# Low parts of the FFN steps' weight pieces: all made on the Pool engine, with the counts, the Pool loop and the Vector form sums adapted

A Trainium2 kernel in raw Bass, reviewed for correctness before it was run.

## The reference

~~~python
import math
import jax, jax.numpy as jnp
from jax import lax
import numpy as np
D_MODEL = 2048
BATCH = 1
SEQ = 256
DEPTH = 1
MIX_WIDTH = D_MODEL
DIFF_WIDTH = MIX_WIDTH // 2
MLA_WIDTH = MIX_WIDTH - DIFF_WIDTH
DH_DIFF = 64
DV_DIFF = 2 * DH_DIFF
H_DIFF = DIFF_WIDTH // DV_DIFF
QK_NOPE = 128
QK_ROPE = 64
QK_HEAD = QK_NOPE + QK_ROPE
V_MLA = 128
H_MLA = MLA_WIDTH // V_MLA
Q_LORA = 512
KV_LORA = 256
ROPE_THETA = 10000.0
D_FF = ((8 * D_MODEL + 3 * 256 - 1) // (3 * 256)) * 256
REL_BUCKETS = 32
REL_MAX_DIST = 128
Q_BLOCK = 128
EPS = 1e-6
Q_DIFF_COLS = H_DIFF * 2 * DH_DIFF
K_DIFF_COLS = H_DIFF * 2 * DH_DIFF
V_DIFF_COLS = H_DIFF * DV_DIFF
IN_COLS = Q_DIFF_COLS + K_DIFF_COLS + V_DIFF_COLS + Q_LORA + KV_LORA + QK_ROPE
def rms_norm(x, g):
    xf = x.astype(jnp.float32)
    y = xf * lax.rsqrt(jnp.mean(xf * xf, axis=-1, keepdims=True) + EPS)
    return (y * g.astype(jnp.float32)).astype(x.dtype)
def t5_bucket(rel):
    nb = REL_BUCKETS // 2
    max_exact = nb // 2
    base = jnp.where(rel > 0, nb, 0)
    n = jnp.abs(rel)
    nf = jnp.maximum(n, 1).astype(jnp.float32)
    large = max_exact + (jnp.log(nf / max_exact) / math.log(REL_MAX_DIST / max_exact)
                         * (nb - max_exact)).astype(jnp.int32)
    large = jnp.minimum(large, nb - 1)
    return base + jnp.where(n < max_exact, n, large)
def rope_tables(seq):
    pos = jnp.arange(seq, dtype=jnp.float32)
    inv = 1.0 / (ROPE_THETA ** (jnp.arange(0, QK_ROPE, 2, dtype=jnp.float32) / QK_ROPE))
    ang = pos[:, None] * inv[None, :]
    return jnp.cos(ang)[:, None, :], jnp.sin(ang)[:, None, :]
def rope_tail(x, cos, sin):
    nope, pe = x[..., :QK_NOPE], x[..., QK_NOPE:]
    half = QK_ROPE // 2
    x1, x2 = pe[..., :half], pe[..., half:]
    c, s = cos.astype(x.dtype), sin.astype(x.dtype)
    return jnp.concatenate([nope, x1 * c - x2 * s, x2 * c + x1 * s], axis=-1)
def to_blocks(t):
    b, s = t.shape[:2]
    return jnp.moveaxis(t.reshape(b, s // Q_BLOCK, Q_BLOCK, *t.shape[2:]), 1, 0)
def from_blocks(t):
    t = jnp.moveaxis(t, 0, 1)
    return t.reshape(t.shape[0], t.shape[1] * t.shape[2], *t.shape[3:])
def differential_attention(q, k, v, lam, rel_bias):
    s = q.shape[1]
    scale = DH_DIFF ** -0.5
    k_pos = jnp.arange(s, dtype=jnp.int32)
    lam32 = lam.astype(jnp.float32)
    def block(args):
        q_blk, i = args
        logits = jnp.einsum('bqhcd,bkhcd->bchqk', q_blk, k).astype(jnp.float32) * scale
        q_pos = i * Q_BLOCK + jnp.arange(Q_BLOCK, dtype=jnp.int32)
        bias = rel_bias[t5_bucket(k_pos[None, :] - q_pos[:, None])]
        logits = logits + jnp.transpose(bias, (2, 0, 1)).astype(jnp.float32)
        p = jax.nn.softmax(logits, axis=-1)
        a = (p[:, 0] - lam32 * p[:, 1]).astype(v.dtype)
        return jnp.einsum('bhqk,bkhe->bqhe', a, v)
    out = lax.map(block, (to_blocks(q), jnp.arange(s // Q_BLOCK, dtype=jnp.int32)))
    return from_blocks(out)
def latent_attention(q, k, v):
    scale = QK_HEAD ** -0.5
    def block(q_blk):
        logits = jnp.einsum('bqhd,bkhd->bhqk', q_blk, k).astype(jnp.float32) * scale
        p = jax.nn.softmax(logits, axis=-1).astype(v.dtype)
        return jnp.einsum('bhqk,bkhd->bqhd', p, v)
    return from_blocks(lax.map(block, to_blocks(q)))
def first_inputs(seed: int = 0) -> dict:
    key = jax.random.key(seed)
    ks = jax.random.split(key, 24)
    f32 = jnp.float32
    L = DEPTH
    def w(k, shape, fan_in, scale=1.0):
        return jax.random.normal(k, shape, f32) * (scale * fan_in ** -0.5)
    def gain(k, shape):
        return 1.0 + 0.02 * jax.random.normal(k, shape, f32)
    return {
        "x": jax.random.normal(ks[0], (BATCH, SEQ, D_MODEL), f32),
        "c": jax.random.normal(ks[1], (BATCH, D_MODEL), f32),
        "rel_bias": 0.5 * jax.random.normal(ks[2], (REL_BUCKETS, H_DIFF), f32),
        "w_ada": w(ks[3], (L, D_MODEL, 6 * D_MODEL), D_MODEL, 0.5),
        "b_ada": 0.1 * jax.random.normal(ks[4], (L, 6 * D_MODEL), f32),
        "g_norm1": gain(ks[5], (L, D_MODEL)),
        "w_in": w(ks[6], (L, D_MODEL, IN_COLS), D_MODEL),
        "g_q_diff": gain(ks[7], (L, DH_DIFF)),
        "g_k_diff": gain(ks[8], (L, DH_DIFF)),
        "lambda_vecs": 0.1 * jax.random.normal(ks[9], (L, 4, DH_DIFF), f32),
        "g_subln": gain(ks[10], (L, DV_DIFF)),
        "g_q_a": gain(ks[11], (L, Q_LORA)),
        "w_q_b": w(ks[12], (L, Q_LORA, H_MLA * QK_HEAD), Q_LORA),
        "g_kv_a": gain(ks[13], (L, KV_LORA)),
        "w_kv_b": w(ks[14], (L, KV_LORA, H_MLA * (QK_NOPE + V_MLA)), KV_LORA),
        "g_q_mla": gain(ks[15], (L, QK_HEAD)),
        "g_k_mla": gain(ks[16], (L, QK_HEAD)),
        "w_out": w(ks[17], (L, MIX_WIDTH, D_MODEL), MIX_WIDTH),
        "g_norm2": gain(ks[18], (L, D_MODEL)),
        "w_gate": w(ks[19], (L, D_MODEL, D_FF), D_MODEL),
        "w_up": w(ks[20], (L, D_MODEL, D_FF), D_MODEL),
        "w_down": w(ks[21], (L, D_FF, D_MODEL), D_FF),
    }
def first_block(x, c, rel_bias, w_ada, b_ada, g_norm1, w_in, g_q_diff, g_k_diff, lambda_vecs,
              g_subln, g_q_a, w_q_b, g_kv_a, w_kv_b, g_q_mla, g_k_mla, w_out,
              g_norm2, w_gate, w_up, w_down):
    b, s, _ = x.shape
    cos, sin = rope_tables(s)
    c_act = jax.nn.silu(c)
    for l in range(DEPTH):
        lambda_init = 0.8 - 0.6 * math.exp(-0.3 * l)
        mod = c_act @ w_ada[l] + b_ada[l]
        sh1, sc1, gt1, sh2, sc2, gt2 = [m[:, None, :] for m in jnp.split(mod, 6, axis=-1)]
        h = rms_norm(x, g_norm1[l]) * (1 + sc1) + sh1
        proj = h @ w_in[l]
        o = 0
        q_d = proj[..., o:o + Q_DIFF_COLS].reshape(b, s, H_DIFF, 2, DH_DIFF); o += Q_DIFF_COLS
        k_d = proj[..., o:o + K_DIFF_COLS].reshape(b, s, H_DIFF, 2, DH_DIFF); o += K_DIFF_COLS
        v_d = proj[..., o:o + V_DIFF_COLS].reshape(b, s, H_DIFF, DV_DIFF); o += V_DIFF_COLS
        cq = proj[..., o:o + Q_LORA]; o += Q_LORA
        ckv = proj[..., o:o + KV_LORA]; o += KV_LORA
        k_pe = proj[..., o:o + QK_ROPE]
        lv = lambda_vecs[l]
        lam = (jnp.exp(jnp.sum(lv[0] * lv[1])) - jnp.exp(jnp.sum(lv[2] * lv[3]))
               + lambda_init)
        q_d = rms_norm(q_d, g_q_diff[l])
        k_d = rms_norm(k_d, g_k_diff[l])
        a_out = differential_attention(q_d, k_d, v_d, lam, rel_bias)
        a_out = (rms_norm(a_out, g_subln[l]) * (1.0 - lambda_init)).reshape(b, s, DIFF_WIDTH)
        q_m = (rms_norm(cq, g_q_a[l]) @ w_q_b[l]).reshape(b, s, H_MLA, QK_HEAD)
        kv = (rms_norm(ckv, g_kv_a[l]) @ w_kv_b[l]).reshape(b, s, H_MLA, QK_NOPE + V_MLA)
        k_nope, v_m = kv[..., :QK_NOPE], kv[..., QK_NOPE:]
        k_m = jnp.concatenate(
            [k_nope, jnp.broadcast_to(k_pe[:, :, None, :], (b, s, H_MLA, QK_ROPE))], axis=-1)
        q_m = rope_tail(rms_norm(q_m, g_q_mla[l]), cos, sin)
        k_m = rope_tail(rms_norm(k_m, g_k_mla[l]), cos, sin)
        b_out = latent_attention(q_m, k_m, v_m).reshape(b, s, MLA_WIDTH)
        mix = jnp.concatenate([a_out, b_out], axis=-1) @ w_out[l]
        x = x + gt1 * mix
        h2 = rms_norm(x, g_norm2[l]) * (1 + sc2) + sh2
        ffn = (jax.nn.silu(h2 @ w_gate[l]) * (h2 @ w_up[l])) @ w_down[l]
        x = x + gt2 * ffn
    return x
MIX_WIDTH_2 = D_MODEL
GROUP_WIDTH = MIX_WIDTH_2 // 4
HEAD_DIM = 128
N_HEADS_PER_MIXER = GROUP_WIDTH // HEAD_DIM
CHUNK = 128
SHORT_CONV = 3
CONFORMER_CONV = 31
POOL_WINDOWS = (2, 4, 8, 16)
POOL_GROUP = GROUP_WIDTH // len(POOL_WINDOWS)
D_FF_2 = ((8 * D_MODEL // 3 + 255) // 256) * 256
PLE_DIM = 256
A_COLS = 2 * GROUP_WIDTH
B_COLS = 3 * GROUP_WIDTH
C_COLS = 2 * GROUP_WIDTH
D_COLS = GROUP_WIDTH
IN_COLS_2 = A_COLS + B_COLS + C_COLS + D_COLS
def _rms(x, g):
    xf = x.astype(jnp.float32)
    y = xf * lax.rsqrt(jnp.mean(xf * xf, axis=-1, keepdims=True) + EPS)
    return (y * g.astype(jnp.float32)).astype(x.dtype)
def _ln(x, g, b):
    xf = x.astype(jnp.float32)
    mu = jnp.mean(xf, axis=-1, keepdims=True)
    xc = xf - mu
    var = jnp.mean(xc * xc, axis=-1, keepdims=True)
    y = xc * lax.rsqrt(var + EPS) * g.astype(jnp.float32) + b.astype(jnp.float32)
    return y.astype(x.dtype)
def _causal_dwconv(x, w):
    k, c = w.shape
    return lax.conv_general_dilated(
        x, w[:, None, :].astype(x.dtype), window_strides=(1,), padding=[(k - 1, 0)],
        dimension_numbers=("NWC", "WIO", "NWC"), feature_group_count=c)
def _mixer_sgu(z, ln_g, ln_b, w_s, b_s):
    bsz, s, _ = z.shape
    n = s // CHUNK
    z = jax.nn.gelu(z)
    u, v = jnp.split(z, 2, axis=-1)
    v = _ln(v.reshape(bsz, s, N_HEADS_PER_MIXER, HEAD_DIM), ln_g, ln_b)
    v = v.reshape(bsz, n, CHUNK, N_HEADS_PER_MIXER, HEAD_DIM)
    mask = jnp.tril(jnp.ones((CHUNK, CHUNK), dtype=bool))
    wm = jnp.where(mask[None], w_s, jnp.zeros((), w_s.dtype))
    sp = jnp.einsum("hts,bnshd->bnthd", wm, v) + b_s.T[:, :, None]
    out = u.reshape(bsz, n, CHUNK, N_HEADS_PER_MIXER, HEAD_DIM) * sp
    return out.reshape(bsz, s, GROUP_WIDTH)
def _mixer_shortconv(z, conv_w):
    h, bg, cg = jnp.split(z, 3, axis=-1)
    return bg * _causal_dwconv(cg * h, conv_w)
def _mixer_conformer(z, conv_w, conv_b, ln_g, ln_b):
    a, g = jnp.split(z, 2, axis=-1)
    h = a * jax.nn.sigmoid(g)
    h = _causal_dwconv(h, conv_w) + conv_b
    h = _ln(h, ln_g, ln_b)
    return jax.nn.silu(h)
def _mixer_pool(z, pool_w, pool_scale):
    bsz, s, _ = z.shape
    zg = z.reshape(bsz, s, len(POOL_WINDOWS), POOL_GROUP)
    cs = jnp.cumsum(zg.astype(jnp.float32), axis=1)
    pos = jnp.arange(1, s + 1, dtype=jnp.int32)
    pooled = []
    for gi, w in enumerate(POOL_WINDOWS):
        c = cs[:, :, gi]
        lagged = jnp.pad(c, ((0, 0), (w, 0), (0, 0)))[:, :s]
        count = jnp.minimum(pos, w).astype(jnp.float32)
        pooled.append((c - lagged) / count[None, :, None])
    pooled = jnp.stack(pooled, axis=2).astype(z.dtype) - zg
    out = jnp.einsum("bsgc,gcd->bsgd", pooled, pool_w).reshape(bsz, s, GROUP_WIDTH)
    return out * pool_scale
def second_inputs(seed: int = 0) -> dict:
    key = jax.random.key(seed)
    ks = jax.random.split(key, 24)
    f = jnp.float32
    L, D, G, H, hd = DEPTH, D_MODEL, GROUP_WIDTH, N_HEADS_PER_MIXER, HEAD_DIM
    nrm = lambda k, shape, scale: jax.random.normal(k, shape, f) * scale
    gain = lambda k, shape: 1.0 + 0.05 * jax.random.normal(k, shape, f)
    return {
        "x": jax.random.normal(ks[0], (BATCH, SEQ, D), f),
        "p": jax.random.normal(ks[1], (DEPTH, BATCH, SEQ, PLE_DIM), f),
        "norm_mix_g": gain(ks[2], (L, D)),
        "w_in": nrm(ks[3], (L, D, IN_COLS_2), D ** -0.5),
        "sgu_ln_g": gain(ks[4], (L, H, hd)),
        "sgu_ln_b": nrm(ks[5], (L, H, hd), 0.02),
        "sgu_w": nrm(ks[6], (L, H, CHUNK, CHUNK), CHUNK ** -0.5),
        "sgu_b": gain(ks[7], (L, H, CHUNK)),
        "sc_conv_w": nrm(ks[8], (L, SHORT_CONV, G), SHORT_CONV ** -0.5),
        "cf_conv_w": nrm(ks[9], (L, CONFORMER_CONV, G), CONFORMER_CONV ** -0.5),
        "cf_conv_b": nrm(ks[10], (L, G), 0.02),
        "cf_ln_g": gain(ks[11], (L, G)),
        "cf_ln_b": nrm(ks[12], (L, G), 0.02),
        "pool_w": nrm(ks[13], (L, len(POOL_WINDOWS), POOL_GROUP, POOL_GROUP), POOL_GROUP ** -0.5),
        "pool_scale": 0.5 + 0.1 * jax.random.normal(ks[14], (L, G), f),
        "w_out": nrm(ks[15], (L, MIX_WIDTH_2, D), MIX_WIDTH_2 ** -0.5),
        "norm_ffn_g": gain(ks[16], (L, D)),
        "w_gate": nrm(ks[17], (L, D, D_FF_2), D ** -0.5),
        "w_up": nrm(ks[18], (L, D, D_FF_2), D ** -0.5),
        "w_down": nrm(ks[19], (L, D_FF_2, D), D_FF_2 ** -0.5),
        "norm_ple_g": gain(ks[20], (L, D)),
        "w_ple_gate": nrm(ks[21], (L, D, D), D ** -0.5),
        "w_ple_proj": nrm(ks[22], (L, PLE_DIM, D), PLE_DIM ** -0.5),
        "final_norm_g": gain(ks[23], (D,)),
    }
def second_block(x, p, norm_mix_g, w_in, sgu_ln_g, sgu_ln_b, sgu_w, sgu_b, sc_conv_w,
              cf_conv_w, cf_conv_b, cf_ln_g, cf_ln_b, pool_w, pool_scale, w_out,
              norm_ffn_g, w_gate, w_up, w_down, norm_ple_g, w_ple_gate, w_ple_proj,
              final_norm_g):
    h = x
    split_at = [A_COLS, A_COLS + B_COLS, A_COLS + B_COLS + C_COLS]
    for i in range(DEPTH):
        y = _rms(h, norm_mix_g[i])
        z = y @ w_in[i]
        za, zb, zc, zd = jnp.split(z, split_at, axis=-1)
        oa = _mixer_sgu(za, sgu_ln_g[i], sgu_ln_b[i], sgu_w[i], sgu_b[i])
        ob = _mixer_shortconv(zb, sc_conv_w[i])
        oc = _mixer_conformer(zc, cf_conv_w[i], cf_conv_b[i], cf_ln_g[i], cf_ln_b[i])
        od = _mixer_pool(zd, pool_w[i], pool_scale[i])
        h = h + jnp.concatenate([oa, ob, oc, od], axis=-1) @ w_out[i]
        y = _rms(h, norm_ffn_g[i])
        h = h + (jax.nn.silu(y @ w_gate[i]) * (y @ w_up[i])) @ w_down[i]
        y = _rms(h, norm_ple_g[i])
        h = h + jax.nn.sigmoid(y @ w_ple_gate[i]) * (p[i] @ w_ple_proj[i])
    return _rms(h, final_norm_g)
def setup_inputs(seed=0):
    out = dict(first_inputs(seed))
    for name, value in second_inputs(seed + 1).items():
        if name != "x":
            out[name + "_2"] = value
    return out
def reference(
    x, c, rel_bias, w_ada, b_ada, g_norm1, w_in, g_q_diff, g_k_diff, lambda_vecs, g_subln,
    g_q_a, w_q_b, g_kv_a, w_kv_b, g_q_mla, g_k_mla, w_out, g_norm2, w_gate, w_up, w_down, p_2,
    norm_mix_g_2, w_in_2, sgu_ln_g_2, sgu_ln_b_2, sgu_w_2, sgu_b_2, sc_conv_w_2, cf_conv_w_2,
    cf_conv_b_2, cf_ln_g_2, cf_ln_b_2, pool_w_2, pool_scale_2, w_out_2, norm_ffn_g_2, w_gate_2,
    w_up_2, w_down_2, norm_ple_g_2, w_ple_gate_2, w_ple_proj_2, final_norm_g_2,
):
    x = first_block(
        x, c, rel_bias, w_ada, b_ada, g_norm1, w_in, g_q_diff, g_k_diff, lambda_vecs, g_subln,
        g_q_a, w_q_b, g_kv_a, w_kv_b, g_q_mla, g_k_mla, w_out, g_norm2, w_gate, w_up, w_down,
    )
    return second_block(
        x, p_2, norm_mix_g_2, w_in_2, sgu_ln_g_2, sgu_ln_b_2, sgu_w_2, sgu_b_2, sc_conv_w_2,
        cf_conv_w_2, cf_conv_b_2, cf_ln_g_2, cf_ln_b_2, pool_w_2, pool_scale_2, w_out_2,
        norm_ffn_g_2, w_gate_2, w_up_2, w_down_2, norm_ple_g_2, w_ple_gate_2, w_ple_proj_2,
        final_norm_g_2,
    )
_drawn_inputs = setup_inputs
def setup_inputs(seed=0):
    import zlib
    import numpy as np
    out = dict(_drawn_inputs(seed))
    spreads = {}
    factors = {'g_norm1': 8.0,
     'g_q_diff': 8.0,
     'g_k_diff': 8.0,
     'lambda_vecs': 8.0,
     'g_subln': 24.021,
     'g_q_a': 8.0,
     'g_kv_a': 8.0,
     'g_q_mla': 8.0,
     'g_k_mla': 8.0,
     'g_norm2': 7.48,
     'sgu_ln_g_2': 49.6,
     'sgu_ln_b_2': 200.0,
     'sgu_b_2': 37.192,
     'cf_conv_b_2': 86.373,
     'cf_ln_g_2': 200.0,
     'cf_ln_b_2': 200.0,
     'norm_ple_g_2': 200.0,
     'norm_mix_g_2': 5.242,
     'pool_w_2': 3.689,
     'pool_scale_2': 8.0,
     'norm_ffn_g_2': 8.0,
     'p_2': 8.0,
     'w_ple_gate_2': 8.0,
     'w_ple_proj_2': 8.0}
    for name, (base, spread) in spreads.items():
        noise = np.random.default_rng([zlib.crc32(name.encode()), seed]).standard_normal(out[name].shape)
        drawn = base * np.exp(spread * noise) if base else spread * noise
        out[name] = __import__('jax').numpy.asarray(drawn.astype(out[name].dtype))
    for name, factor in factors.items():
        out[name] = (out[name] * factor).astype(out[name].dtype)
    return out
~~~

## The kernel before

This version passed the check below.

Parts that the change does not touch are left out, as marked.

~~~python
import math
from contextlib import ExitStack
import concourse.bass as bass
import numpy as np
from concourse import mybir
F32 = mybir.dt.float32
F32R = mybir.dt.float32r
I32 = mybir.dt.int32
ALU = mybir.AluOpType
ACT = mybir.ActivationFunctionType
AX = mybir.AxisListType
P = 128
S = 256
TT = S // P
D = 2048
KT = D // P
NW = 512
PK = 2
UP = KT // PK
DFF = 5632
FFN_STEPS = DFF // NW
RAW, SPLIT = 6, 3
HEADS = 8
DH = 64
NOPE, ROPE, QK = 128, 64, 192
VW = 128
LAMBDA_INIT = 0.8 - 0.6 * math.exp(-0.3 * 0)
EPS = 1e-6
REL_BUCKETS, REL_MAX_DIST = 32, 128
ADA = 4
EIGHTHS = 8
ADA_GROUPS = tuple((0, 2, e) for e in range(EIGHTHS)) + ((3, 5, 1), (3, 5, 0), (2, 3, None))
ADA_FIRST = (0, 4, 8, 12, 16, 20, 24, 28, 32, 48, 64, 80)
ADA_PIECES = ADA_FIRST[-1]
ADA_BANK = 7
G_SHIFT2, G_GATE = 8, 10
FOLD_BEHIND = (26, 29, 32, 35, 38, 41, 44, 47, 51, 54, 56, 59, 61, 64, 67, 69)
FOLDED = range(ADA_FIRST[G_SHIFT2], ADA_FIRST[G_GATE], 2)
# ... lines 39 to 44 left out
AHEAD = SPLIT
GELU_C = math.sqrt(2.0 / math.pi)
CONF_TAPS, SHORT_TAPS = 31, 3
POOL_WINDOWS = (2, 4, 8, 16)
# ... lines 49 to 67 left out
        out.append(inside / np.minimum(t + 1, w) - (s == t))
    return np.stack(out, axis=1).astype(np.float32)
def stages():
    sizes = (("in1", 8 * UP), ("q_b", 3 * 2), ("kv_b", 4), ("out1", 4 * UP),
             ("ffn1", FFN_STEPS * (2 * UP + 4 * 2)), ("in2", 8 * UP), ("out2", 4 * UP),
             ("ffn2", FFN_STEPS * (2 * UP + 4 * 2)), ("ple_g", 4 * UP))
    first, n = {}, 0
    for name, size in sizes:
        first[name] = n
        n += size
    return first, n
FIRST, PIECES = stages()
LO_DVE = FIRST["ffn1"] + AHEAD
LO_MIX, LO_POOL, LO_PLE = FIRST["in2"] + 6, FIRST["ffn2"] + UP, FIRST["ple_g"] + 6
LOW_RANGES = ((LO_DVE, True), (LO_MIX, False), (LO_POOL, True), (LO_PLE, False),
              (PIECES, True))
FFN_PIECES = FFN_STEPS * (2 * UP + 4 * 2)
FFN_HI = 6
CONVENTIONAL = [(part, j) for part in (0, 1) for j in range(2, UP)]
STEP_ORDER = [("c", 0), ("b11", 0), ("c", 1), ("sum_u", 0), ("sum_v", 0), ("b22", 0), ("c", 2), ("sum_w", 0), ("b21", 0), ("c", 3),
              ("sum_z", 0)] + [("c", k) for k in range(4, len(CONVENTIONAL))]
STEP_PIECES = [item for item in STEP_ORDER if item[0] not in ("sum_u", "sum_w", "sum_z")]
M_C0, M_B11, M_C1, M_V, M_B22, M_C2, M_B21, M_C3 = range(8)
LOW_FIRST = M_C3 + 1
GATE_END = 1 + STEP_PIECES.index(("c", UP - 3))
TURN_AFTER = ("c", 4)
SUMS = {"sum_u": 0, "sum_w": 1, "sum_z": 2}
def step_source(m):
    kind, k = STEP_PIECES[m]
    return {"c": CONVENTIONAL[k], "b11": (0, 2 * k), "sum_v": (1, 2 * k), "b22": (1, 2 * k + 1), "b21": (0, 2 * k + 1)}[kind]
def ffn_first(p):
    return next((FIRST[name] for name in ("ffn1", "ffn2") if FIRST[name] <= p < FIRST[name] + FFN_PIECES), None)
def hi_free(p):
    f = ffn_first(p)
    return p + 1 - (FFN_HI if f is not None and p - f >= FFN_HI else SPLIT)
def low_by_dve(p):
    f = ffn_first(p)
    if f is not None and f + 2 * UP <= p < f + FFN_PIECES - UP:
        return M_B11 <= (p - f - 2 * UP) % 24 <= M_C3
    return next(by_dve for end, by_dve in LOW_RANGES if p < end)
LOW_COUNTS, low_totals = [], {True: 0, False: 0}
for low_piece in range(PIECES):
    low_totals[low_by_dve(low_piece)] += 1
    LOW_COUNTS.append((low_by_dve(low_piece), low_totals[low_by_dve(low_piece)]))
LOWS_A_STEP = {True: M_C3, False: 24 - M_C3}
def low_count(p):
    return LOW_COUNTS[p]
IN1_ORDER = (6, 7, 0, 1, 2, 3, 4, 5)
IN1_WOVEN = 3
IN1_BANKS = (0, 2, 4, 2, 0, 2, 0, 2)
LAT_TAIL = 832 - NW
def in1_piece(p):
    if p < UP * IN1_WOVEN:
        return p % IN1_WOVEN, p // IN1_WOVEN
    return p // UP, p % UP
def in1_end(r):
    return 1 + max(p for p in range(8 * UP) if in1_piece(p)[0] == r)
def in1_width(p):
    return LAT_TAIL if in1_piece(p)[0] == 1 else NW
IN2_ORDER = (5, 6, 7, 0, 1, 2, 4, 3)
N_SMALL = 3
N_OUT1, N_OUT2 = 23, 35
N_PLE = 19
MIX_ORDER = (3, 0, 1, 2)
LATE, LATE_TILES = 1, 4
MIX_TILES = [4 * g + k for g in MIX_ORDER for k in range(4)]
OUT2_PIECES = [(u, j) for first, end in ((0, 4), (4, 6), (6, 8)) for u in (0, 1) for j in range(first, end)] + \
    [(u, j) for u in (2, 3) for j in range(UP)]
OUT2_ENDS = (14, 16, 24, 32)
LEAD = 4
AUX = {"cols": (2, 9, 10, 11, 12, 13, 14, 15, 19, 20), "cq": 16, "ckv": 18, "mix1": 21, "gate": 29, "p": 33, "gate2": (34, 35, 40, 41), "h2": (36, 37, 38, 39, 42, 43, 44, 45), "in2": 46, "conf": 54, "pool": 57, "pool_w": 59, "su": 65, "ffn2": 71, "ple": 79}
OPERANDS = {"h1": 0, "cq": 8, "ckv": 10, "mix1": 11, "p": 19, "h2": 20, "in2": 28, "ffn2": 36, "ple": 44}
def aux_bank(b):
    if b in AUX["cols"][:EIGHTHS]:
        return 6
    return 4 + b % (3 if b < AUX["mix1"] else 4)
def aux_before(b):
    return next((k for k in range(b - 1, -1, -1) if aux_bank(k) == aux_bank(b)), None)
def build(nc, io):
    with ExitStack() as ctx:
        def sem(name):
            return ctx.enter_context(nc.semaphore(name))
# ... lines 150 to 153 left out
        y = at("y", 16, [P, TT, D])
        raw = at("raw", 32, [P, RAW, PK, NW])
        w_lo = at("w_lo", 32, [P, RAW, PK, NW], F32R)
        w_hi = at("w_hi", 56, [P, SPLIT, PK, NW], F32R)
        fm_hi = at("fm_hi", 68, [P, KT, S], F32R)
# ... lines 159 to 258 left out
        sums = at("sums", 189, [P, 4, NW])
        def hi_tile(p):
            f = ffn_first(p)
            if f is None:
# ... lines 263 to 265 left out
        emb_kept = nc.dram_tensor("emb_kept", (P, TT, D), F32, kind="Internal").ap()
# ... lines 267 to 269 left out
        ps = ctx.enter_context(nc.psum_tensor("ps", [P, 8, NW], F32))
# ... lines 271 to 316 left out
        def sp_block2(sp, piece):
# ... lines 318 to 337 left out
            sp_ffn(sp, piece, "ffn2", io["w_gate_2"], io["w_up_2"], io["w_down_2"], before_ffn2)
            sp.wait_ge(pieces_used, FIRST["ffn2"] + FFN_PIECES)
            sp.dma_start(final_g[:, :], bass.AP(io["final_norm_g_2"].tensor, 0, [[0, P], [1, D]])).then_inc(final_landed, 16)
            units("ple_g", io["w_ple_gate_2"], range(4))
# ... lines 342 to 374 left out
        def _(sp):
            def piece(p, slot, view, j, u, width=NW):
                if not isinstance(p, int) or p >= RAW:
                    sp.wait_ge(pieces_used, p - RAW + 1)
                sp.dma_start(raw[:, slot, :, 0:width], weight_tile(view, u, j, width)).then_inc(raw_landed[slot], 16)
            def weights(p):
                if p < FIRST["q_b"]:
# ... lines 382 to 449 left out
        def act_block2(env, operand_hi, squares_x, operand_while):
# ... lines 451 to 549 left out
            for u in range(4):
# ... lines 551 to 568 left out
                if u in (1, 2):
                    squares_last(u - 1)
            def scaled(t, first, end):
                act.activation(result[:, t, first:end], result[:, t, first:end], ACT.Copy, scale=x_rstd[:, t:t + 1]).then_inc(last_act, 1)
            act.wait_ge(rstd_ready, 6)
            scaled(0, 0, 1024)
# ... lines 575 to 580 left out
        def act_ffn(env, name, done, operand_while):
# ... lines 582 to 594 left out
            def hidden_hi(n, dst=hid_hi, bank=4):
                act.wait_ge(hidden_turned, n)
                act.activation(dst[:, :, :].rearrange("p k t -> p (k t)"), ps[:, bank:bank + 2, :].rearrange("p b t -> p (b t)"), ACT.Copy)\
                   .then_inc(hid_hi_ready, 1)
            def sum_hi(i, k, summed):
                act.wait_ge(form_summed, i * 4 + 4 * before + summed)
                act.activation(sum_w_hi[k][:, :, :], sum_raw[k][:, :, :], ACT.Copy).then_inc(form_hi, 1)
            def forms(i):
                split_body(i, a, 24, (M_C0, M_B11))
                sum_hi(i, 0, 1)
                split_body(i, a, 24, (M_C1,))
                act.wait_ge(form_summed, i * 4 + 4 * before + 2)
                split_body(i, a, 24, (M_V, M_B22, M_C2))
                act.wait_ge(pieces_used, i * 24 + a + M_B11 + 1)
                act.wait_ge(hidden_ready, i + done + 1)
                act.activation(sums[:, 0, :], ps[:, 4, :], ACT.Copy).then_inc(sum_copied, 1)
# ... lines 611 to 644 left out
        def _(act):
            def split(p, like, rounds, width=NW):
                slot = like % RAW
                act.wait_ge(raw_landed[slot], rounds)
                if like >= SPLIT:
                    act.wait_ge(pieces_used, p + (hi_free(like) - like))
                act.activation(hi_tile(like)[:, :, 0:width], raw[:, slot, :, 0:width], ACT.Copy).then_inc(hi_ready, 1)
            def splits(a, b, width=NW):
                for p in range(a, min(b, PIECES)):
# ... lines 654 to 658 left out
            def operand_hi(dst, gain, banks, first_bank, start=0, shift=None):
                for k in range(start, banks):
# ... lines 661 to 669 left out
                    last.then_inc(stage_hi, 1)
            def squares_x(before, u):
                act.wait_ge(x_cols, before + u + 1)
                cols = slice(u * NW, (u + 1) * NW)
                for t in range(TT):
                    last = act.activation(y[:, t, cols], x[:, t, cols], ACT.Square, accum_out=x_sq[:, 4 * t + u:4 * t + u + 1])
                last.then_inc(x_squared, 1)
            def operand_while(p, unit_pieces, before, bank, gain, late=True, ahead=0):
                if not ahead:
                    splits(p + AHEAD, p + 2 * unit_pieces + AHEAD)
# ... lines 680 to 849 left out
                for t in range(TT):
                    last = act.activation(emb_first[:, t, u * NW:(u + 1) * NW], ps[:, 2 * ((N_PLE + u) % 2) + t, :], ACT.Copy, scale=0.5)
                last.then_inc(unit_read, 1)
            act.wait_ge(rstd_ready, 2)
            scale_second(0)
            scale_second(1)
            embedding_unit(0)
            embedding_unit(1)
            operand_hi(fm_hi, gain2, 2, AUX["h2"], shift=shift2)
            embedding_unit(2)
            splits(f + 1, f + 2)
            operand_hi(fm_hi, gain2, 4, AUX["h2"], 2, shift2)
            embedding_unit(3)
            splits(f + 2, f + 3)
            scale_second(2)
            scale_second(3)
            splits(f + AHEAD, f + AHEAD + 1)
            operand_hi(fm_hi, gain2, 6, AUX["h2"], 4, shift2)
            splits(f + AHEAD + 1, f + AHEAD + 2)
            operand_hi(fm_hi, gain2, 8, AUX["h2"], 6, shift2)
            splits(f + AHEAD + 2, f + 2 * AHEAD)
            act_ffn(act_ffn_env, "ffn1", 0, operand_while)
            act_block2(act_ffn_env, operand_hi, squares_x, operand_while)
        def pool_block2(pool, rests, rest_loop):
            rests(FIRST["in2"] + AHEAD, LO_MIX)
            pool.wait_ge(block2_landed, 5 * 16)
            pool.affine_select(out=sgu_rows[:, :, :], in_=sgu_rows[:, :, :], compare_op=ALU.is_ge, fill=0.0, base=0,
                               pattern=[[0, 4], [-1, P]], channel_multiplier=1).then_inc(sgu_masked, 1)
            pool.wait_ge(part_hi, 5)
            pool.wait_ge(part_lo, 2)
            pool.tensor_tensor(mix_lo[:, 4:8, :], part[:, 0, :, :], mix_hi[:, 4:8, :], ALU.subtract).then_inc(part_lo, 1)
            pool_ffn(rests, rest_loop, pool, "ffn2", LO_POOL - FIRST["ffn2"], True)
            rests(FIRST["ple_g"] + AHEAD, LO_PLE)
        def pool_ffn(rests, rest_loop, pool, name, first, done):
            f = FIRST[name]
            a, before = f + 2 * UP, FFN_STEPS - 1 if done else 0
            rests(f + first, a + M_B11)
            with pool.Fori(0, FFN_STEPS - 2) as i:
                pool.wait_ge(form_lo, i * 3 + 3 * (before + 1))
                rest_loop(i, a, 24, range(LOW_FIRST, 24 + M_B11))
            i = FFN_STEPS - 2
            pool.wait_ge(form_lo, i * 3 + 3 * (before + 1))
            rest_loop(i, a, 24, range(LOW_FIRST, 24))
            p = a + 24 * (FFN_STEPS - 1)
            rests(p, p + UP + AHEAD)
        @block.gpsimd
        def _(pool):
            def mla_operands():
                half, steps = ROPE // 2, [0]
                def stepped(ins):
                    steps[0] += 1
                    ins.then_inc(mla_step, 1)
                    pool.wait_ge(mla_step, steps[0])
                def rope_gains(g):
                    cos, sin = cs[:, :, 0:half], cs[:, :, half:ROPE]
                    g1 = g[:, 0:half].unsqueeze(1).to_broadcast([P, TT, half])
                    g2 = g[:, half:ROPE].unsqueeze(1).to_broadcast([P, TT, half])
                    for k, (a, b) in enumerate(((cos, g1), (sin, g2), (cos, g2), (sin, g1))):
                        last = pool.tensor_tensor(turn[:, k, :, 0:half], a, b, ALU.mult)
                    stepped(last)
                def spread(width, t):
                    return rstd[:, 16 + 8 * t:24 + 8 * t].unsqueeze(2).to_broadcast([P, HEADS, width])
                pool.wait_ge(mla_rstd, 1)
                rope_gains(gk_rope)
                rt = rope_t[:, :, 0:TT * half].rearrange("p a (t c) -> p a t c", t=TT)
                k1, k2 = lat[:, :, 768:768 + half], lat[:, :, 768 + half:832]
                for o, (a, b, op) in enumerate((((k1, 0), (k2, 1), ALU.subtract), ((k2, 2), (k1, 3), ALU.add))):
                    pool.tensor_tensor(rt[:, 0], a[0], turn[:, a[1], :, 0:half], ALU.mult)
                    stepped(pool.tensor_tensor(rt[:, 1], b[0], turn[:, b[1], :, 0:half], ALU.mult))
                    stepped(pool.tensor_tensor(rope_k[:, :, o * half:(o + 1) * half], rt[:, 0], rt[:, 1], op))
                rope_gains(gq_rope)
                for t in range(TT):
                    pool.tensor_tensor(k_pe[:, t, :, :], rope_k[:, t, :].unsqueeze(1).to_broadcast([P, HEADS, ROPE]),
                                       spread(ROPE, t), ALU.mult)
                    pool.tensor_tensor(kv_mla[:, t, :, 0:NOPE], kv_mla[:, t, :, 0:NOPE], spread(NOPE, t), ALU.mult)
                rt = rope_t[:, :, :].rearrange("p a (h c) -> p a h c", h=HEADS)
                for t in range(TT):
                    x1, x2 = q_mla[:, t, :, NOPE:NOPE + half], q_mla[:, t, :, NOPE + half:QK]
                    for o, (a, b, op) in enumerate((((x1, 0), (x2, 1), ALU.subtract), ((x2, 2), (x1, 3), ALU.add))):
                        pool.tensor_tensor(rt[:, 0], a[0], turn[:, a[1], t, 0:half].unsqueeze(1).to_broadcast([P, HEADS, half]), ALU.mult)
                        stepped(pool.tensor_tensor(rt[:, 1], b[0], turn[:, b[1], t, 0:half].unsqueeze(1).to_broadcast([P, HEADS, half]),
# ... lines 931 to 933 left out
            def rest(p, like, width=NW):
                slot = like % RAW
                pool.wait_ge(hi_ready, p + 1)
                pool.tensor_tensor(w_lo[:, slot, :, 0:width], raw[:, slot, :, 0:width], hi_tile(like)[:, :, 0:width],
                                   ALU.subtract).then_inc(lo_ready, 1)
            def rests(a, b, width=NW):
                for p in range(a, min(b, PIECES)):
                    rest(p, p, width)
            def rest_loop(i, a, body, which):
                for m in which:
                    rest(i * body + a + m, a + m)
# ... lines 945 to 963 left out
        def dve_block2(env):
# ... lines 965 to 1118 left out
            dve.scalar_tensor_tensor(mix_lo[:, 8:12, :].rearrange("p k t -> p (k t)"), conf, 0.5,
                                     mix_hi[:, 8:12, :].rearrange("p k t -> p (k t)"), ALU.mult, ALU.subtract).then_inc(part_lo, 1)
            for u in range(4):
                lows(o + OUT2_ENDS[u] + 2)
# ... lines 1123 to 1175 left out
        def dve_ffn(env, name, done, next_gain):
            dve, link = env["dve"], env["link"]
            f = FIRST[name]
            a, before = f + 2 * UP, FFN_STEPS - 1 if done else 0
            def mix_operands():
                full = sum_raw[0][:, :, :].rearrange("p k n -> p (k n)").rearrange("p (k t) -> p k t", t=S)
                first, second = slice(0, P), slice(P, S)
                link(dve.tensor_tensor(full, fm_hi[:, 0:4, :], fm_lo[:, 0:4, :], ALU.add))
                link(dve.tensor_tensor(mixed_tiles[:, 1, :, :], full[:, 0:2, second], full[:, 2:4, second], ALU.subtract))
                link(dve.tensor_tensor(mixed_tiles[:, 2, :, :], mixed_tiles[:, 1, :, :], full[:, 0:2, first], ALU.subtract))
                dve.tensor_tensor(mixed_tiles[:, 3, :, :], full[:, 0:2, first], full[:, 0:2, second], ALU.subtract)
                link(dve.tensor_tensor(mixed_tiles[:, 0, :, :], mixed_tiles[:, 2, :, :], full[:, 2:4, first], ALU.add))
                dve.sem_inc(mixed_raw, 1)
                dve.wait_ge(mixed_hi_ready, 2 if done else 1)
                dve.tensor_tensor(mixed_lo[:, :, :, :], mixed_tiles[:, :, :, :], mixed_hi[:, :, :, :], ALU.subtract).then_inc(mixed_lo_ready, 1)
            def hidden_of(j, up):
                dve.wait_ge(silu_step, j + 1)
# ... lines 1193 to 1205 left out
                    dve.wait_ge(hidden_turned, done)
                hidden_of(done, ps[:, 2:4, :])
            def gate_sums(i):
                dve.wait_ge(pieces_used, i * 24 + a + GATE_END)
                for t in range(TT):
                    last = dve.tensor_tensor(sums[:, t, :], ps[:, t, :], sums[:, t, :], ALU.add)
                last.then_inc(gate_read, 1)
                dve.wait_ge(gate_read, i + done + 2)
            def silu(i):
                dve.wait_ge(tanh_done, i + done + 2)
                dve.scalar_tensor_tensor(silu_t[:, :, :], silu_t[:, :, :], 1.0, sums[:, 0:2, :], ALU.add, ALU.mult).then_inc(silu_step, 1)
            def up_sums(i):
                dve.wait_ge(pieces_used, i * 24 + a + 2 * UP)
                for t in range(TT):
                    last = dve.tensor_tensor(sums[:, 2 + t, :], ps[:, 2 + t, :], sums[:, 2 + t, :], ALU.add)
                last.then_inc(up_read, 1)
                dve.wait_ge(up_read, i + before + 1)
                dve.wait_ge(hidden_turned, i + done + 1)
                hidden_of(i + done + 1, sums[:, 2:4, :])
            def drain_forms(i):
                dve.wait_ge(form_used, i * 3 + 3 * before + 3)
                dve.wait_ge(sum_copied, i + before + 1)
                dve.tensor_tensor(sums[:, 1, :], ps[:, 7, :], sums[:, 0, :], ALU.add).then_inc(drain_step, 1)
                dve.wait_ge(drain_step, i * 2 + 2 * before + 1)
                dve.tensor_tensor(sums[:, 2, :], ps[:, 5, :], sums[:, 1, :], ALU.subtract).then_inc(drain_step, 1)
                dve.wait_ge(drain_step, i * 2 + 2 * before + 2)
                dve.tensor_tensor(sums[:, 1, :], sums[:, 1, :], ps[:, 6, :], ALU.add)
                dve.tensor_tensor(sums[:, 3, :], sums[:, 2, :], ps[:, 6, :], ALU.subtract).then_inc(drained, 1)
                dve.wait_ge(drained, i + before + 1)
            def hidden_lo(n, hi=hid_hi, lo=hid_lo, bank=4):
                dve.wait_ge(hid_hi_ready, n)
                dve.tensor_tensor(lo[:, :, :].rearrange("p k t -> p (k t)"), ps[:, bank:bank + 2, :].rearrange("p b t -> p (b t)"),
                                  hi[:, :, :].rearrange("p k t -> p (k t)"), ALU.subtract).then_inc(hid_lo_ready, 1)
            def landed(i, m):
                p = a + m
                dve.wait_ge(raw_landed[p % RAW], i * (16 * (24 // RAW)) + 16 * (p // RAW + 1))
            def low(i, m):
                p = a + m
                dve.wait_ge(hi_ready, i * 24 + p + 1)
                dve.tensor_tensor(w_lo[:, p % RAW, :, :], raw[:, p % RAW, :, :], hi_tile(p), ALU.subtract).then_inc(lo_dve, 1)
            def sum_low(i, k):
                dve.wait_ge(form_hi, i * 3 + 3 * before + k + 1)
                dve.tensor_tensor(sum_w_lo[k][:, :, :], sum_raw[k][:, :, :], sum_w_hi[k][:, :, :], ALU.subtract).then_inc(form_lo, 1)
            def piece_raw(m):
                return raw[:, (a + m) % RAW, :, :]
            def summed(i, n):
                dve.wait_ge(form_summed, i * 4 + 4 * before + n)
            def forms(i, adds=None):
                if adds:
                    adds(2)
                dve.wait_ge(form_used, i * 3 + 3 * before + 1)
                landed(i, M_B11)
                landed(i, M_V)
                dve.tensor_tensor(sum_raw[0][:, :, :], piece_raw(M_B11), piece_raw(M_V), ALU.add).then_inc(form_summed, 1)
                low(i, M_B11)
                if adds:
                    adds(3)
                low(i, M_C1)
                landed(i, M_B22)
                dve.tensor_tensor(piece_raw(M_V), piece_raw(M_V), piece_raw(M_B22), ALU.add).then_inc(form_summed, 1)
                summed(i, 1)
                dve.tensor_tensor(sum_raw[1][:, :, :], sum_raw[0][:, :, :], piece_raw(M_B22), ALU.add).then_inc(form_summed, 1)
                sum_low(i, 0)
                summed(i, 2)
                low(i, M_V)
                low(i, M_B22)
                low(i, M_C2)
                landed(i, M_B21)
                summed(i, 3)
                dve.tensor_tensor(sum_raw[2][:, :, :], sum_raw[1][:, :, :], piece_raw(M_B21), ALU.add).then_inc(form_summed, 1)
                sum_low(i, 1)
                low(i, M_B21)
                low(i, M_C3)
                summed(i, 4)
                sum_low(i, 2)
            def add_step(i, d):
                m = i * 4 + 4 * done + d
                dve.wait_ge(pieces_used, i * 24 + a + 18 + 2 * d)
                dve.wait_ge(down_read, LEAD + m - 3)
                cols, to = slice(d * NW, (d + 1) * NW), x if done else ungated
                for t in range(TT):
                    last = dve.tensor_tensor(to[:, t, cols], ps[:, 4 + 2 * (d % 2) + t, :], to[:, t, cols], ALU.add)
                last.then_inc(down_read, 1)
            def settle(d):
                cols = slice(d * NW, (d + 1) * NW)
                dve.wait_ge(down_read, LEAD + (FFN_STEPS - 2) * 4 + d + 1)
                link(dve.tensor_tensor(ungated[:, :, cols], ungated[:, :, cols], gate2[:, cols].unsqueeze(1).to_broadcast([P, TT, NW]), ALU.mult))
                link(dve.tensor_tensor(x[:, :, cols], x[:, :, cols], ungated[:, :, cols], ALU.add))
            def add_last(d, end):
                m = 4 * (done + FFN_STEPS - 1) + d
                dve.wait_ge(pieces_used, end)
                cols, b = slice(d * NW, (d + 1) * NW), 2 * ((d + 1) % 2)
                if not done:
                    for t in range(TT):
                        last = dve.tensor_tensor(ps[:, b + t, :], ps[:, b + t, :], gate2[:, cols], ALU.mult)
                    last.then_inc(gated, 1)
                    dve.wait_ge(gated, d + 1)
                dve.wait_ge(down_read, LEAD + m - 3)
                for t in range(TT):
                    last = dve.tensor_tensor(x[:, t, cols], ps[:, b + t, :], x[:, t, cols], ALU.add)
                last.then_inc(down_read, 1)
                dve.wait_ge(down_read, LEAD + m + 1)
                dve.sem_inc(x_cols, 1)
            def step_body(i):
                drain_forms(i)
                hidden_lo(i + done + 1)
                gate_sums(i)
                silu(i)
                up_sums(i)
                add_step(i, 0)
                add_step(i, 1)
            mix_operands()
            if not done:
                dve.wait_ge(emb_spilled, 16)
                link(dve.memset(ungated[:, :, :], 0.0))
            silu_first()
            forms(0)
            with dve.Fori(0, FFN_STEPS - 2) as i:
                step_body(i)
                forms(i + 1, lambda d: add_step(i, d))
            i = FFN_STEPS - 2
            step_body(i)
            hidden_lo(i + done + 2, last_hi, last_lo, 0)
            if not done:
                settle(0)
            add_step(i, 2)
            if not done:
                settle(1)
            add_step(i, 3)
            if not done:
                settle(2)
                settle(3)
# ... lines 1338 to 1344 left out
        def _(dve):
            counts = {"step": 0, "aux": 0, "stage": OPERANDS["cq"], "low": LO_MIX}
            def link(ins):
                counts["step"] += 1
# ... lines 1349 to 1394 left out
            def h2_lo(k):
# ... lines 1396 to 1405 left out
                dve.tensor_tensor(fm_lo[:, 2 * k:2 * k + 2, :].rearrange("p k t -> p (k t)"), stage[:, k % 4, :],
                                  fm_hi[:, 2 * k:2 * k + 2, :].rearrange("p k t -> p (k t)"), ALU.subtract).then_inc(stage_lo, 1)
            def rest(p):
                slot, width = p % RAW, in1_width(p) if p < FIRST["q_b"] else NW
                dve.wait_ge(hi_ready, p + 1)
                dve.tensor_tensor(w_lo[:, slot, :, 0:width], raw[:, slot, :, 0:width], hi_tile(p)[:, :, 0:width],
                                  ALU.subtract).then_inc(lo_dve, 1)
            def modulation(half, shift, shift_bias, gain, scale_bias, norm_gain):
                bank = aux().rearrange("p (b q r) -> p q b r", b=4, q=4)
# ... lines 1415 to 1440 left out
            def h1_lo(k):
                dve.wait_ge(stage_hi, k + 1)
                dve.tensor_tensor(fm_lo[:, 2 * k:2 * k + 2, :], fm_t[:, 2 * k:2 * k + 2, :], fm_hi[:, 2 * k:2 * k + 2, :],
                                  ALU.subtract).then_inc(stage_lo, 1)
            def h1_copy(k):
                bank = aux()
# ... lines 1447 to 1584 left out
            def logits(n):
                q = n % 2
                dve.wait_ge(logits_done, n + 1)
                if n < HEADS:
# ... lines 1589 to 1597 left out
                    dve.tensor_reduce(row_max[:, q, 0:4], probs[:, q, :, :, :].rearrange("p c t k -> p (c t) k"), AX.X, ALU.max,
                                      negate=True).then_inc(maxes, 1)
                else:
                    link(dve.tensor_reduce(row_max[:, q, 0:2], ps[:, 2 * q, :].rearrange("p (t k) -> p t k", t=TT), AX.X, ALU.max,
# ... lines 1602 to 1660 left out
            def embedding_lo(u):
                dve.wait_ge(emb_hi_ready, u + 1)
                dve.tensor_tensor(emb_w_lo[u][:, :, :], emb_raw[u][:, :, :], emb_w_hi[u][:, :, :], ALU.subtract).then_inc(emb_lo_ready, 1)
            following = FIRST["out1"] + AHEAD
            def add_gate(row, bias_row, landed, parts=range(4)):
# ... lines 1666 to 1724 left out
        def pe_block2(env, counts):
# ... lines 1726 to 1791 left out
            o = FIRST["out2"]
            def out_part(u, first, part):
                unit(N_OUT2 - 4 + u, mix_hi, mix_lo, KT, o + first - part.start // PK, mixers=True, part=part)
            out_part(0, 0, range(0, 4))
# ... lines 1796 to 1823 left out
        def pe_ffn(env, name, done, units, aux_before, operand_after):
# ... lines 1825 to 1843 left out
            def low_wait(i, m):
                by_dve, count = low_count(a + m)
                pe.wait_ge(lo_dve if by_dve else lo_ready, i * LOWS_A_STEP[by_dve] + count)
            def three_passes(bank, h, l, wh, wl, start, stop):
                for k, (left, right) in enumerate(((h, wh), (l, wh), (h, wl))):
# ... lines 1849 to 1876 left out
            def sum_wait(i, k):
                pe.wait_ge(form_lo, i * 3 + 3 * before + k + 1)
            def gate_up(i):
                pe.wait_ge(gate_read, i + done + 1)
                for kind, k in STEP_ORDER:
# ... lines 1882 to 1884 left out
                    elif kind == "b11":
                        pe.wait_ge(down_read, LEAD + i * 4 + 4 * done - 1)
                        low_wait(i, m)
                        form(4, plain(0, 0), lambda e: piece_tiles(m, e), True, True).then_inc(pieces_used, 1)
                    elif kind == "sum_u":
                        sum_wait(i, 0)
                        form(5, mixture(1), sum_tiles(0), True, True).then_inc(form_used, 1)
                    elif kind == "sum_v":
                        pe.wait_ge(down_read, LEAD + i * 4 + 4 * done)
                        low_wait(i, m)
                        form(6, mixture(3), lambda e: piece_tiles(m, e), True, True).then_inc(pieces_used, 1)
                    elif kind == "b22":
                        pe.wait_ge(hidden_ready, i + done + 1)
                        low_wait(i, m)
                        form(2, mixture(0), lambda e: piece_tiles(m, e), True, False).then_inc(pieces_used, 1)
                    elif kind == "sum_w":
                        sum_wait(i, 1)
                        form(7, mixture(2), sum_tiles(1), True, True).then_inc(form_used, 1)
                    elif kind == "b21":
                        low_wait(i, m)
                        form(0, plain(2, 0), lambda e: piece_tiles(m, e), False, False).then_inc(pieces_used, 1)
                    else:
                        sum_wait(i, 2)
                        form(1, plain(2, 1), sum_tiles(2), False, False).then_inc(form_used, 1)
                    if (kind, k) == TURN_AFTER:
                        pe.wait_ge(drained, i + before + 1)
                        turn_hidden(i + done + 1)
                pe.wait_ge(hid_lo_ready, i + done + 1)
# ... lines 1913 to 1948 left out
        def _(pe):
            counts = {"aux": 0}
            def fill():
# ... lines 1952 to 1954 left out
                if before is not None:
                    pe.wait_ge(aux_drained, before + 1)
                return ps[:, aux_bank(b), :]
            def turn_tiles(banks, src, start=0):
# ... lines 1959 to 1964 left out
            def turn_y(n, start=0, banks=8):
# ... lines 1966 to 1970 left out
                turn_tiles(banks, src, start)
            def product(hi, lo, kts, p, banks, width=NW, like=None, operand_after=None, mixers=False, part=None, tiles=range(TT)):
                like = p if like is None else like
                for kt in part or range(kts):
# ... lines 1975 to 1978 left out
                    if kt % PK == 0:
                        if operand_after is not None:
                            pe.wait_ge(stage_lo, operand_after + kt // 2 + 1)
                        by_dve, count = low_count(piece)
                        pe.wait_ge(lo_dve if by_dve else lo_ready, p + (kt // PK + count - piece))
                    wh, wl = hi_tile(piece)[:, kt % PK, 0:width], w_lo[:, piece % RAW, kt % PK, 0:width]
                    for t in tiles:
# ... lines 1986 to 1990 left out
                return last
            def unit(r, hi, lo, kts, p, width=NW, operand_after=None, mixers=False, part=None):
                if r >= 2 and (part is None or part.start == 0):
                    pe.wait_ge(unit_read, r - 1)
# ... lines 1995 to 2033 left out
            def sum_gate2(parts):
                pe.wait_ge(gate2_used, KT)
                for q in parts:
                    bank = fill()
                    pe.matmul(bank, ones[:, :], gate2[:, q * NW:(q + 1) * NW], start=True, stop=True).then_inc(aux_filled, 1)
            def spread_gate(row):
                for q in range(4):
                    bank = fill()
                    pe.matmul(bank, ones[32 * q:32 * q + 1, :], row[32 * q:32 * q + 1, :], start=True, stop=True)\
                      .then_inc(aux_filled, 1)
            def turn_x(before, u):
                pe.wait_ge(x_cols, before + u + 1)
                turn_tiles(2, lambda kt, t: x[:, t, (4 * u + kt) * P:(4 * u + kt + 1) * P])
            pe_env = dict(sum_gate2=sum_gate2, turn_x=turn_x, pe=pe, fill=fill, turn_tiles=turn_tiles, turn_y=turn_y, product=product, unit=unit, unit_by_tiles=unit_by_tiles)
# ... lines 2048 to 2227 left out
CONSTANTS = {"pool_m": pool_matrices}
WEIGHTS = ("w_in", "w_q_b", "w_kv_b", "w_out", "w_gate", "w_up", "w_down", "w_in_2", "w_out_2", "w_gate_2", "w_up_2", "w_down_2",
# ... lines 2230 to 2249 left out
def in_columns(inputs):
    b_ada = inputs["b_ada"].reshape(6, D)
    vectors = ((inputs["c"], inputs["g_norm1"], b_ada[0], b_ada[1], inputs["g_norm2"], b_ada[3], b_ada[4], inputs["norm_mix_g_2"]),
               tuple(inputs[k] for k in ("norm_ffn_g_2", "norm_ple_g_2", "sgu_b_2", "cf_ln_g_2", "cf_ln_b_2", "cf_conv_b_2",
                                         "pool_scale_2", "sc_conv_w_2", "g_q_a", "g_kv_a", "g_subln"))
               + (np.tile(inputs["g_q_diff"].reshape(-1), 2), np.tile(inputs["g_k_diff"].reshape(-1), 2),
# ... lines 2256 to 2273 left out
def kernel(**inputs):
# ... lines 2275 to 2284 left out
    for name, a in laid_out(given).items():
        a = _np.ascontiguousarray(a)
        arrays[f"in_{name}"] = a
        io[name] = nc.dram_tensor(f"in_{name}", a.shape, F32, kind="ExternalInput").ap()
    io["out"] = nc.dram_tensor("out_0", (1, S, D), F32, kind="ExternalOutput").ap()
# ... lines 2290 to 2293 left out
~~~

## The change

Inside the looped FFN steps, seven of each 24 weight pieces had their low parts (raw minus high) made by the Vector engine, between the sums that build the Winograd forms. The change gives all 24 to Pool, which then runs one uniform loop of `rest_loop(i, a, 24, range(24))`. The Vector engine keeps only the form sums and their low parts. `low_by_dve` and `LOWS_A_STEP` are changed so that the tensor engine waits on `lo_ready` alone for these pieces.

~~~diff
--- before.py
+++ after.py
@@ -100,17 +100,14 @@
 def hi_free(p):
     f = ffn_first(p)
     return p + 1 - (FFN_HI if f is not None and p - f >= FFN_HI else SPLIT)
 def low_by_dve(p):
-    f = ffn_first(p)
-    if f is not None and f + 2 * UP <= p < f + FFN_PIECES - UP:
-        return M_B11 <= (p - f - 2 * UP) % 24 <= M_C3
     return next(by_dve for end, by_dve in LOW_RANGES if p < end)
 LOW_COUNTS, low_totals = [], {True: 0, False: 0}
 for low_piece in range(PIECES):
     low_totals[low_by_dve(low_piece)] += 1
     LOW_COUNTS.append((low_by_dve(low_piece), low_totals[low_by_dve(low_piece)]))
-LOWS_A_STEP = {True: M_C3, False: 24 - M_C3}
+LOWS_A_STEP = {True: 0, False: 24}
 def low_count(p):
     return LOW_COUNTS[p]
 IN1_ORDER = (6, 7, 0, 1, 2, 3, 4, 5)
 IN1_WOVEN = 3
@@ -882,15 +879,11 @@
             rests(FIRST["ple_g"] + AHEAD, LO_PLE)
         def pool_ffn(rests, rest_loop, pool, name, first, done):
             f = FIRST[name]
             a, before = f + 2 * UP, FFN_STEPS - 1 if done else 0
-            rests(f + first, a + M_B11)
-            with pool.Fori(0, FFN_STEPS - 2) as i:
-                pool.wait_ge(form_lo, i * 3 + 3 * (before + 1))
-                rest_loop(i, a, 24, range(LOW_FIRST, 24 + M_B11))
-            i = FFN_STEPS - 2
-            pool.wait_ge(form_lo, i * 3 + 3 * (before + 1))
-            rest_loop(i, a, 24, range(LOW_FIRST, 24))
+            rests(f + first, a)
+            with pool.Fori(0, FFN_STEPS - 1) as i:
+                rest_loop(i, a, 24, range(24))
             p = a + 24 * (FFN_STEPS - 1)
             rests(p, p + UP + AHEAD)
         @block.gpsimd
         def _(pool):
@@ -1238,12 +1231,8 @@
                                   hi[:, :, :].rearrange("p k t -> p (k t)"), ALU.subtract).then_inc(hid_lo_ready, 1)
             def landed(i, m):
                 p = a + m
                 dve.wait_ge(raw_landed[p % RAW], i * (16 * (24 // RAW)) + 16 * (p // RAW + 1))
-            def low(i, m):
-                p = a + m
-                dve.wait_ge(hi_ready, i * 24 + p + 1)
-                dve.tensor_tensor(w_lo[:, p % RAW, :, :], raw[:, p % RAW, :, :], hi_tile(p), ALU.subtract).then_inc(lo_dve, 1)
             def sum_low(i, k):
                 dve.wait_ge(form_hi, i * 3 + 3 * before + k + 1)
                 dve.tensor_tensor(sum_w_lo[k][:, :, :], sum_raw[k][:, :, :], sum_w_hi[k][:, :, :], ALU.subtract).then_inc(form_lo, 1)
             def piece_raw(m):
@@ -1256,27 +1245,19 @@
                 dve.wait_ge(form_used, i * 3 + 3 * before + 1)
                 landed(i, M_B11)
                 landed(i, M_V)
                 dve.tensor_tensor(sum_raw[0][:, :, :], piece_raw(M_B11), piece_raw(M_V), ALU.add).then_inc(form_summed, 1)
-                low(i, M_B11)
                 if adds:
                     adds(3)
-                low(i, M_C1)
                 landed(i, M_B22)
                 dve.tensor_tensor(piece_raw(M_V), piece_raw(M_V), piece_raw(M_B22), ALU.add).then_inc(form_summed, 1)
                 summed(i, 1)
                 dve.tensor_tensor(sum_raw[1][:, :, :], sum_raw[0][:, :, :], piece_raw(M_B22), ALU.add).then_inc(form_summed, 1)
                 sum_low(i, 0)
-                summed(i, 2)
-                low(i, M_V)
-                low(i, M_B22)
-                low(i, M_C2)
                 landed(i, M_B21)
                 summed(i, 3)
                 dve.tensor_tensor(sum_raw[2][:, :, :], sum_raw[1][:, :, :], piece_raw(M_B21), ALU.add).then_inc(form_summed, 1)
                 sum_low(i, 1)
-                low(i, M_B21)
-                low(i, M_C3)
                 summed(i, 4)
                 sum_low(i, 2)
             def add_step(i, d):
                 m = i * 4 + 4 * done + d
~~~

## The check

The check is the build for the chip, then a run in the instruction-level simulator with its race detector on. The run must end, and the outputs must be finite and agree with the reference within bounds. The ways it can end:

A. it passes
B. a data race: two accesses to the same memory (SBUF, PSUM or DRAM) that nothing orders, a PSUM bank conflict among them
C. a semaphore race: a wait that different increments can meet, or an increment or clear that is not ordered with a wait and can change what the wait sees
D. deadlock or hang: instructions wait on each other for ever, whether the build finds the cycle, the simulator stops, or the run times out
E. NaN or inf turns up in an output or on the way
F. wrong values: finite, but they differ from the reference by more than the check allows
G. a read of memory that was never written or still holds another tile's data, or an access out of bounds
H. the build refuses the kernel: no space, an operand or instruction that the hardware rules do not allow, or a check of the builder such as low-precision accumulation
I. the chip stops the program with an error

## The review, before the run

**Memory layout.** `raw = at("raw", 32, [P, RAW, PK, NW])` and `w_lo = at("w_lo", 32, [P, RAW, PK, NW], F32R)` have the same base and shape. The size is 6·2·512·4 bytes = 24 KiB, and `w_hi` starts at 56 = 32 + 24. So a low part is written in place: `w_lo[slot] = raw[slot] - hi` destroys the raw piece. Any other reader of that raw slot must be ordered before the subtraction.

**Who else reads raw.** In `forms`, the Vector engine reads raw pieces to build the sums:
- `sum_raw[0] = piece_raw(M_B11) + piece_raw(M_V)`
- `piece_raw(M_V) += piece_raw(M_B22)`
- `sum_raw[1] = sum_raw[0] + piece_raw(M_B22)`
- `sum_raw[2] = sum_raw[1] + piece_raw(M_B21)`

Before the change, `low(i, M_B11)`, `low(i, M_B22)` and `low(i, M_B21)` stood after these reads in the same engine's stream. That program order put the reads of the raw data ahead of the overwrites.

**After the change, B11 (m = 1).** Pool's `rest` waits only on `pool.wait_ge(hi_ready, p + 1)`. ScalarE runs `split_body(i, a, 24, (M_C0, M_B11))` before `sum_hi(i, 0, 1)`, so the high part of B11 is posted with no wait on `form_summed`. Pool may then overwrite raw B11.

The Vector read of the same bytes waits on `form_used`, `landed(i, M_B11)` and `landed(i, M_V)`. None of these orders it against Pool in either direction. V is two pieces later in the stream, so Pool can plausibly write first, and the sum would then use B11's low part. This already applies at i = 0 of `ffn1`.

**B22 (m = 4).** ScalarE waits for `form_summed` at 2, then splits V, B22 and C2. Of the two sums that read raw B22, value 2 covers the V sum only. `sum_raw[1]`, which raises the count to 3, still has to read raw B22. Pool's low of B22 needs only `hi_ready` at a + 5, so this pair is unordered too. B21 is probably the same, but the ScalarE lines for it are not shown.

**Slot refill.** The refill of B11's slot by piece a + 7 waits for `pieces_used` of a + 2, that is, for PE's use of B11. That use formerly followed the Vector low, and hence the sum. It now follows Pool's low, so this ordering is lost as well.

**V itself** is safe. Its in-place sum raises `form_summed` to 2, ScalarE waits for that, and Pool waits for the high part.

**Counts.**
- UP = 8, so a = f + 16 and an FFN has 264 pieces.
- Pool does f + first to a, then 10 trips of 24 up to f + 256, then 8 + 3 more. The block-2 Pool code resumes at `in2 + AHEAD`, so there is no gap or overlap.
- `LOWS_A_STEP = {True: 0, False: 24}` matches 24 `lo_ready` increments per trip. `low_by_dve` now falls through to `LOW_RANGES`, which gives Pool these pieces in both FFNs.
- 24 is a multiple of RAW and of FFN_HI, so the slots in `rest_loop` are stable over trips.

**Deadlock.** Pool drops its `form_lo` waits and the Vector engine drops its `hi_ready` waits. Pool works in the order in which ScalarE posts pieces. `landed(i, M_B21)` needs only C0 used, which needs Pool's low of C0. No new cycle appears.

**Semaphores.** `lo_ready` has one producer over these ranges and `lo_dve` gets no increment in them, so no wait can be met by a stray increment.

**Build and numerics.** The subtraction has the same shapes and dtypes and moves to Pool, which already does it for other pieces. Both operands are in SBUF, so the PSUM rule does not matter.

**Least trusted place.** The `rest_loop(i, a, 24, range(24))` range over m = 1, 4 and 6, against the Vector reads of `piece_raw(M_B11)`, `piece_raw(M_B22)` and `piece_raw(M_B21)`. Without a race detector the same fault would show as wrong values.

Chances: A 2%, B 90%, C 2%, D 2%, E 0.5%, F 2.5%, G 0.5%, H 0.3%, I 0.2%.

Forecast: B.

## The result

The version read memory that it had not written, or went out of bounds.

~~~text
RuntimeError: Attempt to read data for sbuf tensor raw_51 (id: 8) accessed memory that's potentially conflicting with
  - w_lo_52 (line 149, 
~~~

## The repair

A later version passed the same check. Against the failing version:

~~~diff
--- before.py
+++ after.py
@@ -876,19 +876,22 @@
             pool.wait_ge(part_lo, 2)
             pool.tensor_tensor(mix_lo[:, 4:8, :], part[:, 0, :, :], mix_hi[:, 4:8, :], ALU.subtract).then_inc(part_lo, 1)
             pool_ffn(rests, rest_loop, pool, "ffn2", LO_POOL - FIRST["ffn2"], True)
             rests(FIRST["ple_g"] + AHEAD, LO_PLE)
         def pool_ffn(rests, rest_loop, pool, name, first, done):
             f = FIRST[name]
             a, before = f + 2 * UP, FFN_STEPS - 1 if done else 0
             rests(f + first, a)
             with pool.Fori(0, FFN_STEPS - 1) as i:
-                rest_loop(i, a, 24, range(24))
+                for m, sums_needed in ((M_C0, 0), (M_B11, 1), (M_V, 2), (M_B22, 3), (M_B21, 4)):
+                    if sums_needed:
+                        pool.wait_ge(form_summed, i * 4 + 4 * before + sums_needed)
+                    rest_loop(i, a, 24, {M_C0: (M_C0,), M_B11: (M_B11, M_C1), M_V: (M_V,), M_B22: (M_B22, M_C2), M_B21: range(M_B21, 24)}[m])
             p = a + 24 * (FFN_STEPS - 1)
             rests(p, p + UP + AHEAD)
         @block.gpsimd
         def _(pool):
             def mla_operands():
                 half, steps = ROPE // 2, [0]
                 def stepped(ins):
                     steps[0] += 1
                     ins.then_inc(mla_step, 1)
~~~

## Why

**The fault.** `raw` and `w_lo` are two tensors over the same bytes: both are placed by `at(..., 32, [P, RAW, PK, NW] ...)`. Pool's `rest` writes `w_lo[:, slot, :, 0:width]` from `raw[:, slot, :, 0:width]`, so it replaces a raw piece by its low part. After that write the slot holds `w_lo` data until the DMA refills it. Any further read through `raw` must come before the write.

The Vector engine has such reads in `forms`, among them `piece_raw(M_B11)`, `piece_raw(M_B22)` (read twice) and `piece_raw(M_B21)`. Before the change, `low(i, M_B11)`, `low(i, M_B22)` and `low(i, M_B21)` followed those reads in the Vector engine's own program. The change removed these calls and gave the pieces to `rest_loop(i, a, 24, range(24))`. There the only gate is `pool.wait_ge(hi_ready, p + 1)`, which for B11 says nothing about the step's Vector sums and for B22 covers only the first two of them.

**The order of events.** Take B11, m = 1 in `STEP_PIECES`; V is m = 3.

- ScalarE splits B11 in `split_body(i, a, 24, (M_C0, M_B11))`, before that step's first wait on `form_summed`. By `hi_free` the split needs `pieces_used` of a - 4, and the load of B11 needs the same.
- Pool's low part of B11 can then run.
- The first sum needs `landed(i, M_V)`. V's load waits for `p - RAW + 1`, which is a - 2, two pieces later. The Vector engine's `form_used` wait and, in the loop, its `adds(2)` can only delay it further.

So Pool can finish first, and the sum then reads through `raw` bytes last written through `w_lo`. This matches the message: a read of `raw_51` in memory "potentially conflicting with" `w_lo_52`.

B22 has the same gap. ScalarE posts its high part after `form_summed` reaches 2, while `sum_raw[1]`, the third increment, still has to read it. For B21 the ScalarE lines are left out.

**The repair.** It touches only the Pool loop. Each step makes four `form_summed` increments: `sum_raw[0]`, the in-place V sum, `sum_raw[1]` and `sum_raw[2]`.

- The wait for 1 before B11 puts Pool's write after the read for `sum_raw[0]`.
- The wait for 3 before B22 puts it after the in-place V sum and `sum_raw[1]`.
- The wait for 4 before B21 puts it after `sum_raw[2]`.

These are real orderings between reader and overwriter, so they cure the fault. They also restore the chain to the refill: the tensor engine uses the piece after its low part, and the DMA waits for that use.

The wait for 2 before V looks redundant, because ScalarE already waits for that count before V's high part. A version without it was not run. C0 has no wait. C1, C2 and the rest only keep their place in the order: 1 + 2 + 1 + 2 + 18 = 24 low parts a trip. `low_by_dve`, `LOWS_A_STEP` and the removed Vector lows are unchanged by the repair, so those parts of the change did not have to be altered for the check to pass.

**Not settled.** The message names neither the piece, the reading instruction nor the trip. B11 is the earliest candidate by the code. Whether B21's wait is needed cannot be told from what is printed.

## On a chip

Yes, it could do harm: nothing in the code keeps Pool from overwriting a raw piece before the Vector engine sums it, and the sum would then silently use a low part in place of the weight, depending on timing. This rests on the code and on the Trainium skill's page "Trainium Architecture — The Big Picture", which says that engines run independently and that unsynchronised access to the same memory is a real hazard; no chip run is shown.

## The review in hindsight

The review named the cause and the place, but chose B at 90% and gave G 0.5%. The deciding step was right: it saw that `raw` and `w_lo` share base and shape, that a low part "destroys the raw piece", and that `hi_ready` is Pool's only gate while the Vector sums still read B11 and B22. The repair adds waits on `form_summed` for those two pieces, and also for V and B21.

The flaw is in the last step, from cause to symptom. It wrote "Pool can plausibly write first, and the sum would then use B11's low part", and later "Without a race detector the same fault would show as wrong values". It did not ask what the simulator does with a read through `raw` of bytes last written through another tensor. Such a read is refused when it happens, as a read of another tile's data.

The numbers to see that Pool would tend to win were in reach. B11 can be loaded and split at `pieces_used` a - 4, while the sum also needs V, which is loaded only at a - 2. With that order and two names over one address, G deserved a large share beside B.

## What to carry to other kernels

When a kernel lays an output tensor over its input and writes in place, list every other reader of the input before moving that write to another engine. Program order on the old engine may have been the only thing that kept the reads ahead of the write, so once the write moves, check that each of those reads is ordered before it, for instance by a semaphore raised when the read completes. In the simulator such a missing order between two tensors over one address can appear first as a refused read of the other tensor's bytes, not as a race, if the overwriting engine gets there first.
